# Two-layer encoder: gated attention, then latent-KV attention with rotary keys

A Trainium2 kernel in Tile, and a series of changes to it. Each change is traced through the code, then its result is given.

The kernel runs two gated attention layers over 576 tokens and 128 cached keys, with operands split into float32r `hi` and `lo` parts and three products per matmul. Python generators registered with `Order` fix the program order from a model of PE time and of the `mm`, `st` and `x` PSUM slots, and the PE keeps that order under `manual_schedule`. ACT and Vector evacuate PSUM, normalise, gate and take softmaxes, while the sync and gpsimd queues move weights, caches and the DRAM tiles `x1d`, `od`, `qd` and `qrd`. The last twelve row tiles of layer a's output projection go through a seven-product block scheme, formed by `block_operands`, `block_weights` and `block_pairs`; layer b prepares its operands with the same `block_operands`. Tile supplies the semaphores and gives each tagged tile a slot at its first write.

## The inputs

The reference program's inputs, by name, type and shape:

~~~text
x_prompt: float32 [1, 512, 2048]
x_sample: float32 [1, 64, 2048]
cache_a_k: float32 [1, 1, 128, 16, 128]
cache_a_v: float32 [1, 1, 128, 16, 128]
cache_b_ckv: float32 [1, 1, 128, 512]
cache_b_krope: float32 [1, 1, 128, 64]
a_ln: float32 [1, 2048]
w_a_in: float32 [1, 2048, 8192]
a_q_norm: float32 [1, 128]
a_k_norm: float32 [1, 128]
a_rel_bias: float32 [1, 16, 257]
w_a_out: float32 [1, 2048, 2048]
b_ln: float32 [1, 2048]
w_b_in: float32 [1, 2048, 3136]
b_q_a_norm: float32 [1, 512]
w_b_uq: float32 [1, 512, 3072]
b_kv_a_norm: float32 [1, 512]
w_b_uk: float32 [1, 512, 2048]
w_b_uv: float32 [1, 512, 2048]
b_q_nope_norm: float32 [1, 128]
b_k_nope_norm: float32 [1, 128]
b_q_rope_norm: float32 [1, 64]
b_k_rope_norm: float32 [1, 64]
w_b_out: float32 [1, 2048, 2048]
~~~

## The kernel

This version passes the check below. Parts that the changes do not touch are left out, as marked.

~~~python
import numpy as np
import concourse.bass as bass
import concourse.tile as tile
from concourse import mybir
F32 = mybir.dt.float32
F32R = mybir.dt.float32r
AF = mybir.ActivationFunctionType
ALU = mybir.AluOpType
P = 128
D = 2048
KT = 16
NS = 64
NP = 512
N = NS + NP
NC = 128
NK = NC + N
PK = NC + NS
H = 16
EPS = 1e-6
BIG = 1e30
HUGE = 3e38
A_SCALE = 128 ** -0.5
B_SCALE = 192 ** -0.5
WH = 512
G_LNA, G_LNB, G_CQ, G_CKV, G_AQ, G_AK, G_QN, G_KN, G_QR, G_KR = 0, 16, 32, 36, 40, 41, 42, 43, 44, 45
N_G = 46
class Order:
    def __init__(self, slots):
        self.now = 0.0
        self.free = {t: [0.0] * n for t, n in slots.items()}
        self.streams = []
        self.count = 0
    def spawn(self, rank, gen):
        self.streams.append([rank, self.count, gen, 0.0])
        self.count += 1
        self.streams.sort(key=lambda s: s[:2])
    def ready_at(self, w):
        if w is None:
            return 0.0
        if isinstance(w, str):
            return min(self.free[w])
        if callable(w):
            return 0.0 if w() else None
        return w
    def run(self):
        while self.streams:
            at = [(self.ready_at(s[3]), s) for s in self.streams]
            at = [(t, s) for t, s in at if t is not None]
            assert at, "streams wait for each other"
            go = next((s for t, s in at if t <= self.now), None)
            if go is None:
                self.now = min(t for t, _ in at)
                continue
            try:
                go[3] = next(go[2])
            except StopIteration:
                self.streams.remove(go)
    def take(self, tag):
        f = self.free[tag]
        f[f.index(min(f))] = float("inf")
    def give(self, tag, after):
        f = self.free[tag]
        f[f.index(float("inf"))] = self.now + after
class Weights:
    def __init__(self, load, parts, ahead):
        self.load, self.parts, self.ahead = load, list(parts), ahead
        self.next, self.got = 0, []
    def prefetch(self, n):
        while len(self.got) < n and self.next < len(self.parts):
            self.got.append(self.load(*self.parts[self.next]))
            self.next += 1
    def get(self, ahead=None):
        self.prefetch((self.ahead if ahead is None else ahead) + 1)
        return self.got.pop(0)
def build(tc, xT, wa_in, wa_out, wb_in, wuq, wuk, wuqr, wuv, wb_out, kcT, vc, ckvcT, krcT, gains, rtab,
          ident, cosT, sinT, yT, kT, vT, ckvT, krT):
    nc = tc.nc
    nc.scalar.preload_act_table_set("natural_log_exp_and_others")
    with tc.manual_schedule(engines={mybir.EngineType.PE}):
        encoder(tc, xT, wa_in, wa_out, wb_in, wuq, wuk, wuqr, wuv, wb_out, kcT, vc, ckvcT, krcT, gains, rtab,
                ident, cosT, sinT, yT, kT, vT, ckvT, krT)
def encoder(tc, xT, wa_in, wa_out, wb_in, wuq, wuk, wuqr, wuv, wb_out, kcT, vc, ckvcT, krcT, gains, rtab,
            ident, cosT, sinT, yT, kT, vT, ckvT, krT):
    nc = tc.nc
    ACT = nc.scalar
    V = nc.vector
    od_ = Order({"mm": 2, "st": 1, "x": 2})
    def pool(name, bufs=1, side="left", space=None):
        kw = dict(name=name, bufs=bufs)
        if space is None:
            kw["side"] = side
            kw["reuse_waits"] = "tile"
        else:
            kw["space"] = space
        g = tc.tile_pool(**kw)
        return g, g.__enter__()
    def close(g):
        g.__exit__(None, None, None)
    g_d, dram = pool("dram", space=bass.MemoryType.DRAM)
    g_p, psum = pool("psum", space=bass.MemoryType.PSUM)
    g_c, cp = pool("const")
    g_w, wp = pool("weights")
    x1d = dram.tile([D, N], F32, name="x1d")
    od = dram.tile([D, N], F32, name="od")
    qrd = dram.tile([D, N], F32, name="qrd")
    qd = dram.tile([D, N], F32, name="qd")
    def ps_of(tag, name):
        od_.take(tag)
        if tag == "x":
            return psum.tile([P, 512], F32, tag="x", bufs=2, name=name)
        return psum.tile([P, 2, 512], F32, tag=tag, bufs=2 if tag == "mm" else 1, name=name)
    def two(ap):
        return ap.rearrange("p (c n) -> p c n", c=2)
    def matmul(out, lhs, rhs, start, stop, **kw):
        n = rhs.shape[-1]
        if rhs.dtype == F32R:
            od_.now += (n / 2.4 + 3) / 1e3 if n >= 256 else 0.213
        else:
            od_.now += 4 * (n / 2.4 + 2) / 1e3
        nc.tensor.matmul(out, lhs, rhs, start=start, stop=stop, **kw)
    def transpose(out, in_):
        od_.now += 0.109 * in_.shape[-1] / P
        nc.tensor.transpose(out=out, in_=in_, identity=idt)
    idt = cp.tile([P, P], F32, name="idt")
    gn = cp.tile([P, N_G], F32, name="gn")
    nc.gpsimd.dma_start(gn, gains)
    nc.gpsimd.dma_start(idt, ident)
    ones = cp.tile([P, P], F32R, name="ones")
    V.memset(ones.bitcast(F32), 1.0)
    blk = cp.tile([P, P], F32R, name="blk")
# ... lines 131 to 133 left out
    gs = cp.tile([P, 8], F32, name="gs")
    epst = cp.tile([P, 1], F32, name="epst")
    V.memset(epst, EPS)
    onet = cp.tile([P, 1], F32, name="onet")
    V.memset(onet, 1.0)
    def gain(col, to, factor):
        V.tensor_scalar_mul(gs[:, to:to + 1], gn[:, col:col + 1], factor)
        return gs[:, to:to + 1]
# ... lines 142 to 147 left out
    gkva = cp.tile([P, 4], F32, name="gkva")
    V.tensor_scalar_mul(gkva, gn[:, G_CKV:G_CKV + 4], -1.0 / 1024)
    gcq = cp.tile([P, 4], F32, name="gcq")
    V.tensor_scalar_mul(gcq, gn[:, G_CQ:G_CQ + 4], -1.0 / 1024)
    def split(src, hi, lo):
        ACT.copy(hi, src)
        V.tensor_tensor(out=lo, in0=src, in1=hi.bitcast(F32), op=ALU.subtract)
    def split_g(src, col, hi, lo):
        ACT.activation(hi, src, AF.Identity, scale=col)
        V.scalar_tensor_tensor(out=lo, in0=src, scalar=col, in1=hi.bitcast(F32),
                               op0=ALU.mult, op1=ALU.subtract)
    def wload(src, name):
        raw = wp.tile([P, WH], F32, tag="wraw", bufs=WRAW, name=name + "r")
        hi = wp.tile([P, WH], F32R, tag="whi", bufs=WHL, name=name + "h")
        lo = wp.tile([P, WH], F32R, tag="wlo", bufs=WHL, name=name + "l")
        nc.sync.dma_start(raw if len(src.shape) == 2 else raw.rearrange("p (w n) -> p w n", w=src.shape[1]), src)
        split(raw, hi, lo)
        return hi, lo
    def parts_of(w2d, tiles, name, n=4):
        for m in tiles:
            for part in range(n):
                yield w2d[m * P:(m + 1) * P, part * WH:(part + 1) * WH], f"{name}{m}_{part}"
    def mm3(out, lhs, rhs, first, last):
        for j, (a, b) in enumerate(((0, 0), (0, 1), (1, 0))):
            for c in range(len(out)):
                matmul(out[c], lhs[a], rhs[c][b], start=first and j == 0, stop=last and j == 2)
    def proj(ps, ws, xs, width, nkt=KT):
        hh = width // 2
        for kt in range(nkt):
            if kt % 4 == 0:
                hi, lo = ws.get()
            s = slice(kt % 4 * P, kt % 4 * P + P)
            mm3([ps[:, c, :hh] for c in range(2)], (hi[:, s], lo[:, s]),
                [[x[:, c * hh:(c + 1) * hh] for x in xs[kt]] for c in range(2)], kt == 0, kt == nkt - 1)
            yield None
    def two_first(parts):
        parts = list(parts)
        return [parts[j // 2 + j % 2 * 4] for j in range(8)] + parts[8:]
    def both(pss, name, ws, xs, before):
        for m in range(2):
            yield "mm"
            pss.append(ps_of("mm", f"{name}{m}"))
        gens = [proj(ps, ws, xs, N) for ps in pss]
        for kt in range(KT):
            yield from before(kt)
            for g in gens[:1] if kt >= KT - 2 else gens:
                next(g)
                yield None
        yield from gens[1]
    def beside(gen, other, n):
        for j, w in enumerate(gen):
            yield w
            if j % n == 0:
                next(other, None)
    def block_operands(o, o2, pool, name):
        L, R = slice(0, 288), slice(288, 576)
        X = {1: [], 2: [], 3: [], 4: [], 5: [], 6: [], 7: []}
        for j in range(8):
            X[1].append([x[:, L] for x in o2[j]])
            X[2].append([x[:, L] for x in o2[j + 8]])
            X[3].append([x[:, R] for x in o2[j + 8]])
        def put(p, j, src):
            if p == 4:
                hi, lo = [x[:, R] for x in o2[j]]
            else:
                hi = pool.tile([P, 288], F32R, tag=f"T{p}", bufs=16, name=f"{name}T{p}h{j}")
                lo = pool.tile([P, 288], F32R, tag=f"T{p}", bufs=16, name=f"{name}T{p}l{j}")
            split(src, hi, lo)
            X[p].append((hi, lo))
        def less(out, a, b):
            V.tensor_tensor(out=out, in0=a, in1=b, op=ALU.subtract)
        def neither(out, a, b):
            V.scalar_tensor_tensor(out=out, in0=a, scalar=-1.0, in1=b, op0=ALU.mult, op1=ALU.subtract)
        def form():
            for j in range(8):
                a, b = o(j)
                less(a[:, L], a[:, L], a[:, R])
                put(5, j, a[:, L])
                less(a[:, R], b[:, R], a[:, R])
                put(7, j, a[:, R])
                neither(b[:, R], b[:, R], a[:, L])
                put(6, j, b[:, R])
                neither(b[:, L], b[:, L], b[:, R])
                late.append(b[:, L])
                yield None
        def last():
            for j in range(8):
                put(4, j, late[j])
        late = []
        return X, form(), last
    SEQ = 5, 1, 2, 6, 4, 7, 3
    def block_weights(w2d, pairs, raw_tile, sum_tile, name):
        def loads():
            for m1, m2 in pairs:
                S = {}
                def block(i, k, c):
                    m, part = (m1, m2)[i - 1], 2 * k - 2 + c
                    return w2d[m * P:(m + 1) * P, part * WH:(part + 1) * WH]
                def add(t, src):
                    nc.gpsimd.dma_start(t, src, accum_op=ALU.add)
                for p in SEQ:
                    for c in range(2):
                        n_ = f"{name}{m1}p{p}{c}"
                        if p == 5:
                            t = S[c] = sum_tile(n_)
                        elif p in (6, 3):
                            t = S[c]
                        else:
                            t = raw_tile(n_)
                        if p in (1, 7):
                            nc.sync.dma_start(t, block(1, 1, c))
                        elif p == 2:
                            nc.sync.dma_start(t, block(1, 2, c))
                        elif p == 4:
                            nc.sync.dma_start(t, block(2, 2, c))
                        elif p == 5:
                            nc.sync.dma_start(t, block(2, 1, c))
                        if p == 5:
                            add(t, block(2, 2, c))
                        elif p == 6:
                            add(t, block(1, 1, c))
                        elif p == 3:
                            add(t, block(1, 2, c))
                        elif p == 7:
                            add(t, block(2, 1, c))
                        yield t, n_
        raws = Ahead(loads(), LOADS)
        for _ in range(14 * len(pairs)):
            src, n_ = raws.get()
            hi = wp.tile([P, WH], F32R, tag="whi", bufs=WHL, name=n_ + "h")
            lo = wp.tile([P, WH], F32R, tag="wlo", bufs=WHL, name=n_ + "l")
# ... lines 279 to 281 left out
        def __init__(self, gen, n):
            self.gen, self.n, self.got = gen, n, []
        def fill(self, n):
            while len(self.got) < n:
                x = next(self.gen, None)
                if x is None:
                    break
                self.got.append(x)
        def get(self):
            self.fill(self.n + 1)
            return self.got.pop(0)
    def block_pairs(w2d, X, pairs, raw_tile, sum_tile, residual, out_tile, done, name):
        L, R = slice(0, 288), slice(288, 576)
        ws = Ahead(block_weights(w2d, pairs, raw_tile, sum_tile, name), WHL - 2)
        for m1, m2 in pairs:
            n_ = f"{name}{m1}"
            x1, x2 = residual(m1), residual(m2)
            y1, y2 = out_tile(m1), out_tile(m2)
            for p in SEQ:
# ... lines 301 to 306 left out
                if p == 5:
                    c5 = b
                ps = a if p in (1, 6, 7) else c5 if p in (5, 3) else b
                for c in range(2):
                    hi, lo = ws.get()
# ... lines 312 to 320 left out
                with tc.high_priority():
                    if p == 7:
                        V.tensor_tensor(out=two(y2), in0=two(y2), in1=ps[:, None, :].to_broadcast((P, 2, 288)),
                                        op=ALU.subtract)
                    else:
                        y, h_, add, op = {5: (y2, R, x2, ALU.subtract), 1: (y1, L, x1, ALU.add),
                                          2: (y1, L, y1, ALU.add), 6: (y1, R, x1, ALU.add),
                                          4: (y2, L, x2, ALU.subtract), 3: (y1, R, y1, ALU.add)}[p]
                        V.tensor_tensor(out=y[:, h_], in0=add[:, h_], in1=ps, op=op)
# ... lines 330 to 335 left out
    def square_sum(acc, src, tp, w, first, name):
        if first:
            ACT.activation(acc, src, AF.Square)
            return
        sq = tp("s1", F32, name + "sq")[:, :w]
        ACT.activation(sq, src, AF.Square)
        V.tensor_tensor(out=acc, in0=acc, in1=sq, op=ALU.add)
# ... lines 343 to 370 left out
    def squares(src, tp, w, ones_ap, name):
        sq = tp("s1", F32, name + "sq")[:, :w]
        ACT.activation(sq, src, AF.Square)
        return (yield from col_sums(sq, tp, w, ones_ap, name, L_SQ))
    def rnorm(sums, n, w, base=None, coef=None, keep=None):
# ... lines 376 to 379 left out
        if plain:
            ACT.activation(two(t), ms, AF.Ln, scale=1.0 / n, bias=epst[:, 0:1])
        else:
            if base is None:
                V.tensor_scalar_add(two(keep), ms, n * EPS)
                ms = two(keep)
            else:
                V.scalar_tensor_tensor(out=ms, in0=two(base), scalar=coef, in1=ms, op0=ALU.mult, op1=ALU.add)
            ACT.activation(two(t), ms, AF.Ln, scale=1.0 / n)
        ACT.activation(y, t, AF.Exp, scale=-0.5)
        y = y.bitcast(F32)
        ACT.activation(t, y, AF.Square)
        V.scalar_tensor_tensor(out=two(t), in0=ms, scalar=n * EPS if plain else 0.0, in1=two(t),
                               op0=ALU.add, op1=ALU.mult)
        od_.give("st", L_ST)
        V.scalar_tensor_tensor(out=t, in0=t, scalar=3.0 * n, in1=y, op0=ALU.subtract, op1=ALU.mult)
        return t
    def scaled(raw, col, z):
        V.scalar_tensor_tensor(out=raw, in0=raw, scalar=col, in1=z, op0=ALU.mult, op1=ALU.mult)
    def raw_of(ps, tp, w, name):
        raw = tp("raw", F32, name)[:, :w]
        ACT.copy(two(raw), ps[:, :, :w // 2])
        od_.give("mm", L_M)
        return raw
    def gate(ps, rs, dst, tp, name):
        V.tensor_tensor(out=two(dst), in0=ps, in1=two(rs), op=ALU.mult)
        u = tp("s1", F32, name + "u")[:, :N]
        ACT.activation(u, dst, AF.Abs)
        ACT.activation(u, u, AF.Exp, scale=-1.0)
        ACT.activation(u, u, AF.Ln, bias=onet[:, 0:1])
        V.scalar_tensor_tensor(out=u, in0=dst, scalar=0.0, in1=u, op0=ALU.min, op1=ALU.subtract)
        ACT.activation(u, u, AF.Exp)
        V.tensor_tensor(out=dst, in0=dst, in1=u, op=ALU.mult)
    def softmax(s_ps, w, nb, pp, name):
        pr = pp.tile([P, 512], F32, tag="P", bufs=2, name=name + "P")[:, :w]
        sm = pp.tile([P, 4], F32, tag="sm", bufs=4, name=name + "sm")
        V.tensor_tensor_reduce(out=pr, in0=s_ps, in1=nb, op0=ALU.add, op1=ALU.min, scale=1.0,
                               scalar=HUGE, accum_out=sm[:, 0:1])
        od_.give("x", L_X)
        ACT.activation(pr, pr, AF.Exp, bias=sm[:, 0:1], scale=-1.0, accum_out=sm[:, 1:2])
        V.reciprocal(sm[:, 2:3], sm[:, 1:2])
        V.tensor_scalar_mul(pr, pr, sm[:, 2:3])
        return pr
    def attention(score, scored, tailing, nb, nbs, pt, late, pp, name):
        pr, done = {}, {}
        def s_tile(i):
            yield "x"
            s = ps_of("x", f"{name}s{i}")
            if i < 0:
                score(s[:, :256], 0, 0, 256)
                with tc.high_priority():
                    pr[i] = softmax(s[:, :PK], PK, nbs, pp, name + "s")
            else:
                w = (i + 1) * P
                score(s[:, :max(w, 256)], NS + i * P, PK, max(w, 256))
# ... lines 435 to 437 left out
        def t_tile(i):
# ... lines 439 to 441 left out
            if i < 0:
                transpose(tps[:, :P], pr[i][:, :P])
                transpose(tps[:NS, P:2 * P], pr[i][:, P:PK])
                pts = pp.tile([P, 2 * NS], F32, tag="pts", bufs=1, name=name + "pts")
# ... lines 446 to 448 left out
                pr[i] = pts
            else:
                for kt in range(i + 1):
                    transpose(tps[:, kt * P:(kt + 1) * P], pr[i][:, kt * P:(kt + 1) * P])
# ... lines 453 to 458 left out
        def o_tile(i):
# ... lines 460 to 465 left out
            if i < 0:
                matmul(o[:, :NS], vcache, pr[i][:, :NS], start=True, stop=False)
                matmul(o[:, :NS], vnew, pr[i][:NS, NS:], start=False, stop=True)
                c, n = 0, NS
            else:
                for kt in range(4):
                    q0 = min(kt, 2)
# ... lines 473 to 489 left out
    def make_pt(pp):
        pt = []
        for x in "hl":
            t = pp.tile([P, 13, P], F32R, name="pt" + x)
            V.memset(t[:, 11, :].bitcast(F32), 0.0)
            pt.append(t)
        return pt
    g_t1, t1 = pool("t1")
    g_o, op_ = pool("oa")
    g_at, ap_ = pool("atta", side="right")
    def tpa(tag, dt, name):
        return ap_.tile([P, N], dt, tag=tag, bufs={"acc": 1, "s1": S1A, "s2": S2A, "s3": S3A, "raw": 3}.get(tag, 2), name=name)
# ... lines 502 to 506 left out
    def load_x(kt):
        x = op_.tile([P, N], F32, tag="o", bufs=16, name=f"x{kt}")
        xs.append(x)
        nc.sync.dma_start(x, xT[kt * P:(kt + 1) * P, :])
        hi = t1.tile([P, N], F32R, tag="hl", bufs=32, name=f"hh{kt}")
        lo = t1.tile([P, N], F32R, tag="hl", bufs=32, name=f"hl{kt}")
        split_g(x, gn[:, G_LNA + kt:G_LNA + kt + 1], hi, lo)
        h.append((hi, lo))
# ... lines 515 to 517 left out
    EX = ap_.tile([P, N], F32, name="EX")
    rs = ap_.tile([P, N], F32, name="rs")
    ptA = make_pt(ap_)
    nbA = []
    for i in range(2):
        t = ap_.tile([P, 512], F32, name=f"nbA{i}")
# ... lines 524 to 527 left out
    def stats_a(acc):
        st = yield from col_sums(acc, tpa, N, ones, "lna", L_LN)
        z = rnorm(st, D, N, keep=EX)
        V.tensor_scalar_mul(rs, z, -0.5 / D)
        state["ln"] = od_.now + L_RS
    def head_a(hd):
        n_ = f"a{hd}"
        got = {}
        def qk_chain(which, ps):
            col = gak if which else gaq
            raw = raw_of(ps, tpa, N, f"{n_}raw{which}")
            if which:
                kc = ap_.tile([P, NC], F32, tag="kc", bufs=2, name=n_ + "kc")
                nc.sync.dma_start(kc, kcT[hd * P:(hd + 1) * P, :])
            yield lambda: state["ln"]
            st = yield from halves(raw, tpa, N, f"{n_}{which}")
# ... lines 544 to 547 left out
            if which == 0:
                hi = ap_.tile([P, N], F32R, tag="qh", bufs=1, name=n_ + "qh")
                lo = ap_.tile([P, N], F32R, tag="ql", bufs=1, name=n_ + "ql")
                split(raw, hi, lo)
            else:
                nc.gpsimd.dma_start(kT[hd * P:(hd + 1) * P, :], raw)
                hi = ap_.tile([P, NK], F32R, tag="kh", bufs=1, name=n_ + "kh")
                lo = ap_.tile([P, NK], F32R, tag="kl", bufs=1, name=n_ + "kl")
# ... lines 556 to 559 left out
        def v_chain(pss, tag):
            yield lambda: state["ln"]
            vt = tpa("raw", F32, n_ + "vt")
            for j, ps in enumerate(pss):
# ... lines 564 to 566 left out
                od_.give(tag, L_M)
            nc.gpsimd.dma_start(vT[hd * P:(hd + 1) * P, :], vt)
            vs = ap_.tile([P, 2, P], F32, tag="vs", bufs=2, name=n_ + "vs")
            nc.sync.dma_start(vs[:, 0, :], vc[hd * P:(hd + 1) * P, :])
            yield max(od_.now, state["ln"]) + 2.0
            yield "x"
# ... lines 573 to 580 left out
            vh = ap_.tile([P, 512], F32R, tag="vh", bufs=1, name=n_ + "vh")
            vl = ap_.tile([P, 512], F32R, tag="vl", bufs=1, name=n_ + "vl")
# ... lines 583 to 585 left out
        def g_chain(ps):
            sg = op_.tile([P, N], F32, tag="o", bufs=16, name=n_ + "sg")
            if hd == 0:
                ACT.copy(two(sg), ps)
                od_.give("st", L_M)
                ps = two(sg)
            yield lambda: state["ln"]
            gate(ps, rs, sg, tpa, n_)
            if hd > 0:
                od_.give("mm", L_M)
            got["g"] = sg, max(od_.now, state["ln"]) + L_G
        def bias():
            T = ap_.tile([P, 256], F32, tag="T", bufs=2, name=n_ + "T")
            nc.sync.dma_start(T, rtab[hd * P:(hd + 1) * P, :])
            nb = nbA[hd % 2]
            nbs = ap_.tile([P, PK], F32, tag="nbs", bufs=1, name=n_ + "nbs")
            V.tensor_scalar(out=nb[:, 256:], in0=T, scalar1=T[:, 0:1], scalar2=-1.0,
                            op0=ALU.subtract, op1=ALU.mult)
            V.tensor_copy(nbs, nb[:, 256:256 + PK])
            V.memset(nb[0:64, 448:], BIG)
            return nb, nbs
# ... lines 607 to 610 left out
            def score(out, q0, k0, n):
                mm3([out], (qh[:, q0:q0 + P], ql[:, q0:q0 + P]), [(kh[:, k0:k0 + n], kl[:, k0:k0 + n])],
                    True, True)
            def scored():
                state["scored"] = hd
            def late():
                if "v" not in got or "g" not in got:
                    return None
                vh, vl, vs = got["v"]
                return ([lambda kt, t=t: t[:, kt * P:(kt + 1) * P] for t in (vh, vl)],
                        vs[:, 0, :], vs[:NS, 1, :], got["g"])
# ... lines 622 to 646 left out
        for which in range(4):
# ... lines 648 to 652 left out
            elif which == 2:
                od_.spawn(1, v_chain([ps[:, :, :288]], "mm"))
            else:
                od_.spawn(1, g_chain(ps[:, :, :288]))
    oA = [None] * H
    def layer_a():
        for hd in range(H):
            yield from head_a(hd)
        state["in"] = True
    def heads_a(kt):
        for j in range(kt, min(kt + 3, H)):
            if o2[j] is None:
                if j > kt and oA[j] is None:
                    break
                yield lambda: oA[j] is not None
                hi = t1.tile([P, N], F32R, tag="hl", bufs=32, name=f"oh{j}")
                lo = t1.tile([P, N], F32R, tag="hl", bufs=32, name=f"ol{j}")
                split(oA[j], hi, lo)
                o2[j] = hi, lo
    wo = Weights(wload, two_first(parts_of(wa_out, range(4), "wao")), 3)
    first = []
    def out_first_a():
        yield lambda: state["in"]
        yield from both(first, "ao", wo, o2, heads_a)
    od_.spawn(5, layer_a())
    od_.spawn(6, out_first_a())
    od_.run()
    close(g_at)
    g_T, Tp = pool("blocksa", side="right")
    X, form_a, last_a = block_operands(lambda j: (oA[j], oA[j + 8]), o2, Tp, "ao")
    g_ao, aop = pool("aout", side="right")
    def tpo(tag, dt, name):
        return aop.tile([P, N], dt, tag=tag, bufs=1 if tag in ("s1", "acc") else 2, name=name)
    acc = tpo("acc", F32, "lnb_acc")
    def raw_a(name):
        return op_.tile([P, WH], F32, tag="o", bufs=16, name=name)
    def residual_a(m):
        xr = tpo("xr", F32, f"xr{m}")
        nc.sync.dma_start(xr, xT[m * P:(m + 1) * P, :])
        return xr
    def done_a(m, x1):
        nc.gpsimd.dma_start(x1d[m * P:(m + 1) * P, :], x1)
        square_sum(acc, x1, tpo, N, m == 0, f"lnb{m}")
    def out_a():
        for m in range(4):
            xr = residual_a(m)
            if m < 2:
                ps = first[m]
            else:
                yield "mm"
                ps = ps_of("mm", f"ao{m}")
                yield from beside(proj(ps, wo, o2, N), form_a, 4)
            x1 = tpo("x1", F32, f"x1_{m}")
            V.tensor_tensor(out=two(x1), in0=ps[:, :, :288], in1=two(xr), op=ALU.add)
            od_.give("mm", L_M)
            done_a(m, x1)
        last_a()
        yield from block_pairs(wa_out, X, [(m, m + 1) for m in range(4, KT, 2)], raw_a, raw_a, residual_a,
                               lambda m: tpo("x1", F32, f"x1_{m}"), done_a, "ao")
    od_.spawn(5, out_a())
    od_.run()
    close(g_o)
    close(g_t1)
    g_b, bp = pool("keepb")
    rs = bp.tile([P, N], F32, name="rsb")
    ckv = [(bp.tile([P, NK], F32R, name=f"ckvh{m}"), bp.tile([P, NK], F32R, name=f"ckvl{m}")) for m in range(4)]
    KR = (bp.tile([P, NK], F32R, name="KRh"), bp.tile([P, NK], F32R, name="KRl"))
    sh_b, sl_b = (bp.tile([P, N], F32R, tag="sg", bufs=SGB, name=f"lnb_s{j}") for j in range(2))
    split(acc, sh_b, sl_b)
    close(g_ao)
    close(g_T)
    g_x1, x1p = pool("x1", side="right")
    g_l, lp = pool("lat")
    g_r, lrp = pool("latraw")
    def tpl(tag, dt, name):
        if tag == "raw":
            return lrp.tile([P, N], dt, tag="raw", bufs=RAWB, name=name)
        bufs = {"s1": SB, "s2": SB, "s3": S3}.get(tag, 1)
        return lp.tile([P, N], dt, tag=tag, bufs=bufs, name=name)
    h = []
    for m in range(KT):
        x1 = tpl("raw", F32, f"bx{m}")
        nc.gpsimd.dma_start(x1, x1d[m * P:(m + 1) * P, :])
        hi = x1p.tile([P, N], F32R, tag="x1", bufs=32, name=f"bh{m}")
        lo = x1p.tile([P, N], F32R, tag="x1", bufs=32, name=f"bl{m}")
        split_g(x1, gn[:, G_LNB + m:G_LNB + m + 1], hi, lo)
        h.append((hi, lo))
    cq = [(lp.tile([P, N], F32R, name=f"cqh{m}"), lp.tile([P, N], F32R, name=f"cql{m}")) for m in range(4)]
    EX = lp.tile([P, N], F32, name="EXb")
    cos = lp.tile([P, N], F32, name="cos")
    sin = lp.tile([P, N], F32, name="sin")
    nc.gpsimd.dma_start(cos, cosT)
    nc.gpsimd.dma_start(sin, sinT)
    flag = {"ln": False, "cq": False, "ckv": 0, "scored": -1, "gates": 0, "heads": 0, "rot": 0, "prepared": 0, "tail": -1}
    gates, heads, vals = {}, {}, {}
    raws = []
    def stats_b():
        yield od_.now + L_LB
        yield "st"
        st = ps_of("st", "lnb_st")
        for j, s in enumerate((sh_b, sl_b)):
            for c in range(2):
                matmul(st[:, c, :288], ones, s[:, c * 288:(c + 1) * 288], start=j == 0, stop=j == 1)
        z = rnorm((st, lp.tile([P, N], F32, tag="s1", bufs=SB, name="lnb_t"), sl_b), D, N, keep=EX)
        V.tensor_scalar_mul(rs, z, -0.5 / D)
        flag["ln"] = True
    def rope(x, name):
        sw = tpl("sw", F32, name + "sw")
        for j in range(4):
            i = j ^ 1
            nc.sync.dma_start(sw[j * 32:(j + 1) * 32, :], x[i * 32:(i + 1) * 32, :])
        V.tensor_tensor(out=x, in0=x, in1=cos, op=ALU.mult)
        V.tensor_tensor(out=sw, in0=sw, in1=sin, op=ALU.mult)
        V.tensor_tensor(out=x, in0=x, in1=sw, op=ALU.add)
    cq_acc = lp.tile([P, N], F32, name="cq_acc")
    ckv_acc = lp.tile([P, N], F32, name="ckv_acc")
    def q_latent(m, ps):
        raw = raw_of(ps, tpl, N, f"cqraw{m}")
        raws.append(raw)
        square_sum(cq_acc, raw, tpl, N, m == 0, f"cq{m}")
        if m < 3:
            return
        mine = raws[:]
        raws.clear()
        yield lambda: flag["ln"]
        st = yield from col_sums(cq_acc, tpl, N, ones, "cq", 6.0)
        z = rnorm(st, 512, N, base=EX, coef=512 * EPS / D)
        for j in range(4):
            scaled(mine[j], gcq[:, j:j + 1], z)
            split(mine[j], *cq[j])
        yield od_.now + L_CQ
        flag["cq"] = True
    def kv_latent(m, ps):
# ... lines 786 to 788 left out
        cc = lp.tile([P, NC], F32, tag="cc", bufs=1, name=f"cc{m}")
        nc.sync.dma_start(cc, ckvcT[m * P:(m + 1) * P, :])
        split(cc, ckv[m][0][:, :NC], ckv[m][1][:, :NC])
        if m < 3:
# ... lines 793 to 795 left out
        for j in range(4):
            scaled(raws[j], gkva[:, j:j + 1], z)
            nc.gpsimd.dma_start(ckvT[j * P:(j + 1) * P, :], raws[j])
            split(raws[j], ckv[j][0][:, NC:], ckv[j][1][:, NC:])
    def rotary_key(ps):
        raw = raw_of(ps, tpl, N, "krraw")
        st = yield from squares(raw, tpl, N, blk, "kr")
        scaled(raw, gkr, rnorm(st, 64, N, base=EX, coef=64 * EPS / D))
        rope(raw, "kr")
        nc.gpsimd.dma_start(krT, raw[:64, :])
        split(raw, KR[0][:, NC:], KR[1][:, NC:])
        cc = lp.tile([P, NC], F32, tag="cc", bufs=1, name="krc")
        nc.sync.dma_start(cc, krcT)
        split(cc, KR[0][:, :NC], KR[1][:, :NC])
    def gate_of(hd, ps, tp):
        yield lambda: flag["ln"]
        sg = bp.tile([P, N], F32, tag="sg", bufs=SGB, name=f"g{hd}sg")
        gate(ps[:, :, :288], rs, sg, tp, f"g{hd}")
        od_.give("mm", L_M)
        gates[hd] = sg, od_.now + L_G
    def latents():
        ws = Weights(wload, parts_of(wb_in, LAT, "wb"), LAHEAD)
        for m in LAT:
            yield "mm"
            ps = ps_of("mm", f"lat{m}")
            yield from proj(ps, ws, h, N)
            od_.spawn(1, q_latent(m, ps) if m < 4 else kv_latent(m - 4, ps) if m < 8 else rotary_key(ps)
                      if m == 8 else gate_of(m - 9, ps, tpl))
    def queries():
        order = []
        for pr in range(8):
            order += parts_of(wuqr, [pr], "wr", 1)
            order += parts_of(wuq, [2 * pr, 2 * pr + 1], "wq", 1)
        wr = Weights(wload, order, 1)
        wr.prefetch(1)
        yield lambda: flag["cq"]
        for n in range(24):
            pr, j = n // 3, n % 3
            yield lambda: flag["rot"] >= n - DEEP
            yield "mm"
            ps = ps_of("mm", f"u{n}")
            yield from proj(ps, wr, cq, N, 4)
            od_.spawn(1, query_chain(2 * pr + j - 1, ps) if j else rotary_chain(pr, ps))
    def query_chain(hd, ps):
        n_ = f"q{hd}"
        raw = raw_of(ps, tpl, N, n_ + "raw")
        st = yield from squares(raw, tpl, N, ones, n_)
        scaled(raw, gqn, rnorm(st, P, N))
        nc.gpsimd.dma_start(qd[hd * P:(hd + 1) * P, :], raw)
        yield od_.now + L_CH
        flag["rot"] += 1
    def rotary_chain(pr, ps):
        n_ = f"r{pr}"
        raw = raw_of(ps, tpl, N, n_ + "raw")
        st = yield from squares(raw, tpl, N, blk, n_)
        scaled(raw, gqr, rnorm(st, 64, N))
        rope(raw, n_)
        hi = tpl("qrh", F32R, n_ + "hi")
        lo = tpl("qrl", F32R, n_ + "lo")
        split(raw, hi, lo)
        for j in range(2):
            a = slice(j * 64, j * 64 + 64)
            r0 = (2 * pr + j) * P
            nc.sync.dma_start(qrd[r0:r0 + 64, :], hi[a, :].bitcast(F32))
            nc.sync.dma_start(qrd[r0 + 64:r0 + 128, :], lo[a, :].bitcast(F32))
        yield od_.now + L_CH
        flag["rot"] += 1
    od_.spawn(0, stats_b())
    od_.spawn(5, latents())
    od_.spawn(3, queries())
    od_.run()
    close(g_r)
    close(g_l)
    g_h, hp = pool("headsb")
    def tph(tag, dt, name):
        return hp.tile([P, NK], dt, tag=tag, bufs={"s1": S1H, "s2": S2H, "s3": 1}.get(tag, 2), name=name)
    mask = hp.tile([P, 512], F32, name="mask")
    V.memset(mask, 0.0)
    V.memset(mask[0:64, 448:], BIG)
    ptB = make_pt(hp)
    o2, since = [None] * H, [0.0] * H
    def gates_b():
        ws = Weights(wload, parts_of(wb_in, range(11, 25), "wb"), 1)
        for hd in range(2, H):
            yield lambda: flag["heads"] >= hd - GA
            yield "mm"
            ps = ps_of("mm", f"g{hd}")
            for _ in proj(ps, ws, h, N):
                flag["gates"] += hd == H - 1
                yield None
            yield lambda: flag["heads"] >= hd - SGB + 1
            od_.spawn(2, gate_of(hd, ps, tph))
    def prepare():
        order = []
        for hd in range(H):
            order += parts_of(wuk, [hd], "wk", 1)
            if hd % 2 == 0:
                order += parts_of(wuv, [hd // 2], "wv", 2)
        ws = Weights(wload, order, 1)
        for hd in range(H):
            yield lambda: flag["scored"] >= hd - 2
            yield "mm"
            ps = ps_of("mm", f"b{hd}k")
            yield from proj(ps, ws, ckv, NK, 4)
            od_.spawn(1, key_chain(hd, ps))
            if hd % 2 == 0:
                yield lambda: flag["heads"] >= hd - VA
                yield from values_of(hd // 2, [ws.get(), ws.get(0)])
    def values_of(pr, w):
        n_ = f"v{pr}"
        VH = hp.tile([P, 4, 256], F32R, tag="VH", bufs=2, name=n_ + "VH")
        VL = hp.tile([P, 4, 256], F32R, tag="VL", bufs=2, name=n_ + "VL")
        VS = hp.tile([P, 2, 256], F32, tag="VS", bufs=2, name=n_ + "VS")
        for blkset in ((0, 128), (192, 320, 448, 576)):
            yield "mm"
            ps = ps_of("mm", f"{n_}v{len(blkset)}")
            pv = ps.rearrange("p a (b n) -> p (a b) n", n=256)
            for j, t0 in enumerate(blkset):
                for kt in range(4):
# ... lines 915 to 917 left out
            with tc.high_priority():
                if len(blkset) == 2:
                    ACT.copy(VS[:, 0, :], pv[:, 0, :])
                    V.tensor_copy(VS[:NS, 1, :], pv[:NS, 1, :])
                else:
                    split(pv, VH, VL)
            od_.give("mm", L_V)
        vals[pr] = VH, VL, VS
    got = {}
    def key_chain(hd, ps):
# ... lines 928 to 933 left out
        hi = hp.tile([P, NK], F32R, tag="kh", bufs=1, name=n_ + "h")
        lo = hp.tile([P, NK], F32R, tag="kl", bufs=1, name=n_ + "l")
# ... lines 936 to 938 left out
    def fetch():
        for hd in range(H):
            n_ = f"b{hd}q"
            raw = hp.tile([P, N], F32, tag="qf", bufs=1, name=n_ + "f")
            nc.gpsimd.dma_start(raw, qd[hd * P:(hd + 1) * P, :])
            yield lambda: flag["scored"] >= hd - 1
            qr = hp.tile([P, N], F32R, tag="QR", bufs=1, name=n_ + "QR")
            nc.gpsimd.dma_start(qr, qrd[hd * P:(hd + 1) * P, :])
            hi = hp.tile([P, N], F32R, tag="qh", bufs=1, name=n_ + "h")
            lo = hp.tile([P, N], F32R, tag="ql", bufs=1, name=n_ + "l")
# ... lines 949 to 951 left out
    def attend_one(hd):
        yield lambda: (hd, 0) in got and (hd, 1) in got and flag["tail"] >= hd - 1
        yield from attend(hd)
    def attend(hd):
        n_ = f"b{hd}"
        (qh, ql, qr), (kh, kl) = got[hd, 0], got[hd, 1]
        def score(out, q0, k0, n):
            mm3([out], (qh[:, q0:q0 + P], ql[:, q0:q0 + P]), [(kh[:, k0:k0 + n], kl[:, k0:k0 + n])], True, False)
            matmul(out, qr[:, q0:q0 + P], KR[0][:, k0:k0 + n], start=False, stop=False)
            matmul(out, qr[:, q0:q0 + P], KR[1][:, k0:k0 + n], start=False, stop=True)
        def scored():
            flag["scored"] = hd
        def tailing():
            flag["tail"] = hd
        def late():
            if hd // 2 not in vals or hd not in gates:
                return None
            VH, VL, VS = vals[hd // 2]
            c0 = (hd % 2) * P
            return ([lambda kt, t=t: t[:, kt, c0:c0 + P] for t in (VH, VL)], VS[:, 0, c0:c0 + P],
                    VS[:NS, 1, c0:c0 + P], gates[hd])
        yield from attention(score, scored, tailing, mask, mask[:, :PK], ptB, late, hp, n_)
        flag["heads"] = hd + 1
        sg = gates[hd][0]
        nc.gpsimd.dma_start(od[hd * P:(hd + 1) * P, :], sg)
        if hd >= H - DIRECT:
            yield lambda: flag["gates"] == KT and o2[hd - 1] is not None
            out_split(hd, sg)
    def out_split(kt, o):
        hi = x1p.tile([P, N], F32R, tag="x1", bufs=32, name=f"boh{kt}")
        lo = x1p.tile([P, N], F32R, tag="x1", bufs=32, name=f"bol{kt}")
        split(o, hi, lo)
        o2[kt] = hi, lo
        since[kt] = od_.now
    def reload(kt):
        o = tph("s1", F32, f"bo{kt}")[:, :N]
        nc.sync.dma_start(o, od[kt * P:(kt + 1) * P, :])
        out_split(kt, o)
    def reloads():
        for j in range(H - DIRECT):
            yield lambda: flag["gates"] > j and flag["heads"] > j
            reload(j)
            yield od_.now + L_RE
    def heads_in(kt):
        yield lambda: o2[kt] is not None
        yield since[kt] + 4.0
    wo = Weights(wload, two_first(parts_of(wb_out, range(4), "wbo")), 3)
    first = []
    def out_first():
        yield lambda: flag["gates"] == KT
        yield from both(first, "bo", wo, o2, heads_in)
# ... lines 1003 to 1009 left out
    od_.run()
    close(g_h)
    close(g_b)
    g_bo, bo = pool("bout")
    def raw_b(name):
        return bo.tile([P, WH], F32, tag="o", bufs=16, name=name)
    def residual_b(m):
        xr = bo.tile([P, N], F32, tag="xr", bufs=2, name=f"bxr{m}")
        nc.sync.dma_start(xr, x1d[m * P:(m + 1) * P, :])
        return xr
    def out_tile_b(m):
        return bo.tile([P, N], F32, tag="y", bufs=2, name=f"by{m}")
    def done_b(m, y):
        nc.gpsimd.dma_start(yT[m * P:(m + 1) * P, :], y)
    def pair_b(j):
        t = []
        for kt in (j, j + 8):
            t.append(bo.tile([P, N], F32, tag="o", bufs=16, name=f"bf{kt}"))
            nc.gpsimd.dma_start(t[-1], od[kt * P:(kt + 1) * P, :])
        return t
    oB = Ahead((pair_b(j) for j in range(8)), 5)
    X, form_b, last_b = block_operands(lambda j: oB.get(), o2, bo, "bo")
    def out_b():
        for m in range(4):
            xr = residual_b(m)
            if m < 2:
                ps = first[m]
            else:
                yield "mm"
                ps = ps_of("mm", f"bo{m}")
# ... lines 1040 to 1048 left out
    od_.run()
    close(g_bo)
    close(g_x1)
    for g in (g_w, g_c, g_p, g_d):
        close(g)
L_G, L_CQ, L_M, L_V, L_LN, L_HA, L_LB = 5.8, 10.0, 1.5, 5.0, 5.0, 8.0, 4.0
ATT = "t0 s2 t1 s3 o-1 t2 t3"
DIRECT, GA, WRAW, WHL, SGB, DEEP, VA, LOADS = 2, 2, 3, 5, 2, 2, 2, 3
LAT = (0, 1, 2, 3, 8, 4, 5, 6, 7, 9, 10)
LAHEAD = 1
RAWB, SB, S1H, S2H, S3 = 7, 4, 3, 1, 1
S1A, S2A, S3A, L_RS = 3, 2, 1, 5.0
L_SQ, L_RN, L_SP, L_X, L_SM, L_T, L_RE, L_CH, L_ST = 7.0, 11.5, 4.6, 2.3, 3.5, 2.9, 1.2, 4.0, 4.0
_OUTS = [("yT", (D, N)), ("kT", (D, N)), ("vT", (D, N)), ("ckvT", (512, N)), ("krT", (64, N))]
def lay_out(x_prompt, x_sample, cache_a_k, cache_a_v, cache_b_ckv, cache_b_krope, a_ln, w_a_in, a_q_norm, a_k_norm,
# ... lines 1064 to 1066 left out
    def tiles(w, width=P):
        k, m = w.shape
        return c(np.asarray(w).reshape(k // P, P, m // width, width).transpose(2, 1, 0, 3).reshape(
            m // width * P, k // P * width))
# ... lines 1071 to 1085 left out
    f["krcT"] = c(np.tile(np.asarray(cache_b_krope)[0, 0].T, (2, 1)))
    def cols(v):
        return np.asarray(v)[0].reshape(-1, P).T
    def twice(v):
        return np.tile(np.asarray(v)[0], 2)[:, None]
# ... lines 1091 to 1104 left out
def kernel(**inputs):
# ... lines 1106 to 1109 left out
    args = {k: nc.dram_tensor(k, a.shape, F32, kind="ExternalInput").ap() for k, a in arrays.items()}
    for k, s in _OUTS:
        args[k] = nc.dram_tensor(k, s, F32, kind="ExternalOutput").ap()
# ... lines 1113 to 1115 left out
    def tok(a):
        return np.ascontiguousarray(a[:, :NS].T)[None], np.ascontiguousarray(a[:, NS:].T)[None]
# ... lines 1118 to 1122 left out
    def heads(a):
        return a.reshape(1, 1, a.shape[1], H, P)
    return yp, ys, heads(kp), heads(vp), cp[None], rp[None], heads(ks), heads(vs), cs[None], rs[None]
~~~

## The check

Each version is built for the chip and then run in the instruction-level simulator with its race detector on. The run must end, and the outputs must be finite and agree with the reference within bounds. A version can fail by a data race (a PSUM bank conflict among them), a semaphore race, a deadlock, NaN or inf, wrong values, a read of memory that it has not written, or a refusal by the build. The simulator fills memory that was never written with NaN and refuses most reads of bytes that still belong to an earlier tile. Tile gives a tile its slot at its first write; tiles of one tag take their slots in the order in which the code first writes them, while other ready work may be reordered; a deadlock over slots is found when the kernel is built.

## Change 1, to the kernel above

~~~diff
--- before.py
+++ after.py
@@ -723,16 +723,20 @@
     close(g_T)
     g_x1, x1p = pool("x1", side="right")
     g_l, lp = pool("lat")
-    g_r, lrp = pool("latraw")
+    g_r0, lr0 = pool("latraw0")
+    g_r1, lr1 = pool("latraw1")
+    turn = [-1]
     def tpl(tag, dt, name):
         if tag == "raw":
-            return lrp.tile([P, N], dt, tag="raw", bufs=RAWB, name=name)
+            turn[0] += 1
+            k = turn[0] % RAWB
+            return (lr1 if k < 3 else lr0).tile([P, N], dt, tag=f"raw{k}", bufs=1, name=name)
         bufs = {"s1": SB, "s2": SB, "s3": S3}.get(tag, 1)
         return lp.tile([P, N], dt, tag=tag, bufs=bufs, name=name)
     h = []
     for m in range(KT):
         x1 = tpl("raw", F32, f"bx{m}")
-        nc.gpsimd.dma_start(x1, x1d[m * P:(m + 1) * P, :])
+        nc.sync.dma_start(x1, x1d[m * P:(m + 1) * P, :])
         hi = x1p.tile([P, N], F32R, tag="x1", bufs=32, name=f"bh{m}")
         lo = x1p.tile([P, N], F32R, tag="x1", bufs=32, name=f"bl{m}")
         split_g(x1, gn[:, G_LNB + m:G_LNB + m + 1], hi, lo)
@@ -864,7 +868,8 @@
     od_.spawn(5, latents())
     od_.spawn(3, queries())
     od_.run()
-    close(g_r)
+    close(g_r1)
+    close(g_r0)
     close(g_l)
     g_h, hp = pool("headsb")
     def tph(tag, dt, name):
~~~

The change splits the `latraw` pool into `latraw0` and `latraw1`, gives `raw` tiles seven single-slot tags in a fixed turn, and loads `x1d` rows through `nc.sync`. Two things are to be checked: whether each `raw{k}` tile's last reader can finish without needing the tile seven turns later, and whether each sync load of `x1d` waits for the gpsimd store in `done_a`.

In `kv_latent` the loop `for j in range(4):` scales, stores and splits `raws[j]`, so `raws[0]` keeps its `raw{k}` slot until projection `m = 7` supplies `raws[3]`. Projections 5 to 7 cost 3 x 16 x 6 matmuls of 0.123, or 35.4 in `Order`. `queries()` at rank 3 precedes `latents()` at rank 5, and `DEEP` 2 keeps three queries open. Such a round takes about 22 (2.95, `L_SQ` 7.0, `L_CH` 4.0, two `L_ST` turns of 4.0), 8.9 of it query matmuls. The latent work spans over two rounds: six queries, plus `raws[1]` and `raws[2]`, precede `raws[3]`.

The seventh successor's `ACT.copy(two(raw), ps[:, :, :w // 2])` waits for the slot of `raws[0]`, and its `ps` keeps one of two `mm` slots. For a query, the column sums that `squares` takes on the PE wait for that copy. `Order` places them at rank 1 about `L_SQ` 7.0 later, so the manually ordered PE keeps the remaining latent matmuls behind them. `raws[3]` is never written; `raws[0]` is never freed.

`x1d` is a Tile DRAM tile, so each sync load waits for its store. The circle alone stops the build.

Verdict: it deadlocks.

Result: the version deadlocked.

~~~text
DeadlockException: Deadlock detected!
Tile q6raw_14983 (needed by I-14984, InstTensorCopy from kernel.py::401) is waiting for a slot of tag 'raw4' of pool 'latraw0' (bufs=1); all of that tag's slots are held by ckvraw0_14482.
Tile wq9_0h_15180 (needed by I-15183, InstTensorCopy from kernel.py::153) is waiting for a slot of tag 'whi' of pool 'weights' (bufs=5); all of that tag's slots are held by wb6_0h_14866, wb6_1h_15074, wb6_2h_15155, wq8_0h_15111, wr4_0h_15008.
Tile wq10_0r_15332 (needed by I-15335, InstDMACopy from kernel.py::163) is waiting for a slot of tag 'wraw' of pool 'weights' (bufs=3); all of that tag's slots are held by wb6_3r_15301, wq9_0r_15179, wr5_0r_15263.
If the tiles on a line above must be live at the same time, raise bufs= for their tag or give some of them another tag.
[cut]
~~~

## Change 2, to the kernel above

~~~diff
--- before.py
+++ after.py
@@ -726,13 +726,13 @@
     g_r, lrp = pool("latraw")
     def tpl(tag, dt, name):
         if tag == "raw":
-            return lrp.tile([P, N], dt, tag="raw", bufs=RAWB, name=name)
+            return lrp.tile([P, N], dt, tag=tag, bufs=RAWB, name=name)
         bufs = {"s1": SB, "s2": SB, "s3": S3}.get(tag, 1)
         return lp.tile([P, N], dt, tag=tag, bufs=bufs, name=name)
     h = []
     for m in range(KT):
         x1 = tpl("raw", F32, f"bx{m}")
-        nc.gpsimd.dma_start(x1, x1d[m * P:(m + 1) * P, :])
+        nc.sync.dma_start(x1, x1d[m * P:(m + 1) * P, :])
         hi = x1p.tile([P, N], F32R, tag="x1", bufs=32, name=f"bh{m}")
         lo = x1p.tile([P, N], F32R, tag="x1", bufs=32, name=f"bl{m}")
         split_g(x1, gn[:, G_LNB + m:G_LNB + m + 1], hi, lo)
~~~

The change issues the reloads of `x1d` into the `bx{m}` tiles from `nc.sync` instead of `nc.gpsimd`, and writes the tag in `tpl` as `tag=tag`. Two things are to be checked: whether each reload still waits for the gpsimd store of those rows in `done_a`, and whether no `bx{m}` load waits for a `raw` slot whose release depends on a later sync-queue DMA.

`x1d` comes from `dram.tile([D, N], F32, name="x1d")`, so Tile records its accesses. Its rows are written by `nc.gpsimd.dma_start(x1d[m * P:(m + 1) * P, :], x1)` in `done_a`, which `out_a` calls and hands to `block_pairs`; `od_.run()` has traced those stores before the `bx{m}` loop starts. Each reload is a read after a recorded write and waits on the store's semaphore, whichever queue issues it. The Trainium skill's page "DMA: Bandwidth & Descriptors" states that the full count of 16 means all data has landed.

`tag=tag` stands under `if tag == "raw":`, so the tag stays `raw`. Sixteen `bx{m}` tiles share `RAWB` = 7 slots, and `bx7` onward waits for the tile seven earlier. `split_g` reads that tile with one ACT and one Vector instruction, which need `gn` and two `x1` slots; 16 x 2 tiles fill exactly the 32. Neither needs a sync DMA that the code issues later, so every slot is released and the sync queue moves on.

Verdict: it passes the check.

Result: the version passed the check.

## Change 3, to the kernel above

~~~diff
--- before.py
+++ after.py
@@ -724,9 +724,13 @@
     g_x1, x1p = pool("x1", side="right")
     g_l, lp = pool("lat")
     g_r, lrp = pool("latraw")
+    turn = [3]
+    for j in range(RAWB):
+        lrp.tile([P, 1], F32, tag=f"raw{j}", bufs=1, name=f"raw{j}")
     def tpl(tag, dt, name):
         if tag == "raw":
-            return lrp.tile([P, N], dt, tag="raw", bufs=RAWB, name=name)
+            turn[0] += 1
+            return lrp.tile([P, N], dt, tag=f"raw{turn[0] % RAWB}", bufs=1, name=name)
         bufs = {"s1": SB, "s2": SB, "s3": S3}.get(tag, 1)
         return lp.tile([P, N], dt, tag=tag, bufs=bufs, name=name)
     h = []
~~~

The change gives the `raw` tiles one single-slot tag per turn, first declaring a one-column tile for each tag that nothing writes. Two things are to be checked: whether those unwritten tiles leave each `raw{j}` slot free and wide enough for a `[P, N]` tile, and whether each `raw{j}` tile's last reader can finish without needing the tile seven turns later.

The loop calls `lrp.tile([P, 1], F32, tag=f"raw{j}", ...)` seven times, and each result is dropped unwritten. A slot is given at the first write and sized to the widest tile of its tag, so all seven slots start free and hold a `[P, N]` tile.

Each tag now returns after seven turns. `kv_latent` reads `raws[0]` in the loop that also needs `raws[3]`, hence after projection `m = 7`. Between them stand three projections of 96 matmuls at 0.123, 35.4 in all. Queries have rank 3 against 5, three open at once; a round of three lasts about 22, with 8.9 of query matmuls, so at least six query tiles enter, besides `raws[1]` and `raws[2]`.

The tile seven turns after `raws[0]` therefore comes before `raws[3]`. Its copy in `raw_of` waits for `raws[0]`; the copy's source keeps one of two `mm` slots; for a query, the column sums that `squares` takes on the PE about `L_SQ` 7.0 later wait for that copy; the PE, in program order, never reaches the rest of the latent matmuls. `raws[3]` never appears, so `raws[0]` is never released: a deadlock.

Verdict: it deadlocks.

Result: the version deadlocked.

~~~text
DeadlockException: Deadlock detected!
Tile q6raw_14987 (needed by I-14988, InstTensorCopy from kernel.py::401) is waiting for a slot of tag 'raw1' of pool 'latraw' (bufs=1); all of that tag's slots are held by ckvraw0_14486.
Tile wq9_0h_15184 (needed by I-15187, InstTensorCopy from kernel.py::153) is waiting for a slot of tag 'whi' of pool 'weights' (bufs=5); all of that tag's slots are held by wb6_0h_14870, wb6_1h_15078, wb6_2h_15159, wq8_0h_15115, wr4_0h_15012.
Tile wq10_0r_15336 (needed by I-15339, InstDMACopy from kernel.py::163) is waiting for a slot of tag 'wraw' of pool 'weights' (bufs=3); all of that tag's slots are held by wb6_3r_15305, wq9_0r_15183, wr5_0r_15267.
If the tiles on a line above must be live at the same time, raise bufs= for their tag or give some of them another tag.
[cut]
~~~

## Change 4, to the kernel above

~~~diff
--- before.py
+++ after.py
@@ -221,13 +221,13 @@
         def form():
             for j in range(8):
                 a, b = o(j)
-                less(a[:, L], a[:, L], a[:, R])
+                less(a[:, L], a[:, R], a[:, L])
                 put(5, j, a[:, L])
                 less(a[:, R], b[:, R], a[:, R])
+                less(b[:, R], b[:, R], a[:, L])
+                put(6, j, b[:, R])
                 put(7, j, a[:, R])
-                neither(b[:, R], b[:, R], a[:, L])
-                put(6, j, b[:, R])
-                neither(b[:, L], b[:, L], b[:, R])
+                less(b[:, L], b[:, L], b[:, R])
                 late.append(b[:, L])
                 yield None
         def last():
~~~

The change swaps the operands of the first `less` in `form`, replaces both `neither` calls with `less`, and moves `put(7, ...)` after `put(6, ...)`. Two things are to be checked: whether `a[:, R]` keeps its value until `put(7, ...)` reads it, and whether the signs of `X[5]`, `X[6]` and `X[4]` match the weights and the adds and subtracts in `block_pairs`.

`less(a[:, R], b[:, R], a[:, R])` runs while `b[:, R]` is still original. The instructions between it and `put(7, j, a[:, R])` write `b[:, R]` and the tiles of `put(6, ...)`, and read `a[:, L]`. Nothing writes `a[:, R]`, so `X[7]` holds bR - aR as it should.

With original halves aL, aR, bL, bR, `X[5]` is now aR - aL, where it was aL - aR. `X[6]` is bR - aR + aL, where `neither` gave aR - aL - bR. The last `less` gives `X[4]` = bL - bR - aL + aR, also the negative of the earlier value. `block_weights` and `block_pairs` keep their signs. The half `y2[:, L]` must contain + W22 bL. Weight `block(2, 2, c)` meets bL only at `p == 4`, since `X[3]`, `X[5]`, `X[6]` and `X[7]` have no bL and `X[2]` takes `block(1, 2, c)`. The table entry `4: (y2, L, x2, ALU.subtract)` subtracts that product, so + bL in `X[4]` leaves - W22 bL. `done_a` stores such rows to `x1d`, and layer b computes from them. The values are wrong.

Verdict: it gives wrong values.

Result: the version gave wrong values.

~~~text
output 0 (1, 512, 2048): relative error 2.607e+00 (under 2e-2 is asked for); farthest at (0, 97, 1017): 439.48944091796875 for -60.48659896850586
output 1 (1, 64, 2048): relative error 2.106e+00 (under 2e-2 is asked for); farthest at (0, 8, 1952): 405.4822082519531 for -110.16593170166016
output 2 (1, 1, 512, 16, 128): relative error 4.512e-07 (under 2e-2 is asked for); farthest at (0, 0, 143, 8, 111): -1.624829649925232 for -1.6248488426208496
output 3 (1, 1, 512, 16, 128): relative error 4.495e-07 (under 2e-2 is asked for); farthest at (0, 0, 287, 0, 104): -4.083019256591797 for -4.083001136779785
output 4 (1, 1, 512, 512): relative error 1.340e+00 (under 2e-2 is asked for); farthest at (0, 0, 249, 427): -12.867980003356934 for 22.21209144592285
[cut]
~~~
